# A change to a kernel

A Trainium2 kernel in raw Bass. Each change is traced through the code before it is run; then its result is given, and at the end why.

## The inputs

From the reference program:

~~~python
D_MODEL = 1024
BATCH = 1
SEQ = 256
DEPTH = 2
HGRN_HEADS = 8
HGRN_EXPAND = 128
HGRN_VDIM = 128
HGRN_KEY_WIDTH = HGRN_HEADS * HGRN_EXPAND
HGRN_VAL_WIDTH = HGRN_HEADS * HGRN_VDIM
HGRN_SCALE = HGRN_EXPAND ** -0.5
CHUNK = 64
F_MIN = 1e-6
CONV_CH = D_MODEL
CONV_K = 3
D_FF = 2816
N_EXPERTS = 8
TOP_K = 2
EPS = 1e-6
N_DENSE = (DEPTH + 1) // 2
N_MOE = DEPTH // 2
IN_SPLITS = (HGRN_KEY_WIDTH, HGRN_KEY_WIDTH, HGRN_VAL_WIDTH, HGRN_VAL_WIDTH,
             CONV_CH, CONV_CH, CONV_CH, D_MODEL, D_MODEL)
IN_WIDTH = sum(IN_SPLITS)
DEPTH_2 = 4
N_MIXERS = 3
N_HYENA = (DEPTH_2 + 2) // 3
N_ATTN = (DEPTH_2 + 1) // 3
N_POOL = DEPTH_2 // 3
HY_ORDER = 2
HY_SHORT = 3
HY_EMB = 33
HY_BANDS = (HY_EMB - 1) // 2
HY_FW = 64
HY_INNER = 2
HY_TARGET = 1e-2
HY_FAST_PCT = 0.3
HY_SLOW_PCT = 1.5
HY_MIN_DECAY = math.log(HY_TARGET) / HY_SLOW_PCT
HY_MAX_DECAY = math.log(HY_TARGET) / HY_FAST_PCT
HEAD_DIM = 64
N_HEADS = D_MODEL // HEAD_DIM
N_KV = N_HEADS // 4
WINDOW = 128
def setup_inputs(seed=0):
    out = dict(first_inputs(seed))
    for name, value in second_inputs(seed + 1).items():
        if name != "x":
            out[name + "_2"] = value
    return out
def setup_inputs(seed=0):
    import zlib
    import numpy as np
    out = dict(_drawn_inputs(seed))
    spreads = {}
    factors = {'lower_bounds': 3.55,
     'norm_mix_2': 2.992,
     'hy_b_in_2': 4.079,
     'hy_conv_b_2': 3.91,
     'hy_f_b1_2': 3.917,
     'hy_f_freq_2': 8.0,
     'at_q_gain_2': 8.0,
     'at_k_gain_2': 8.0,
     'at_sink_2': 8.0,
     'pl_b_2': 3.997,
     'pl_scale_2': 38.231,
     'norm_ffn_2': 4.029,
     'hy_b_out_2': 4.496,
     'rel_table_2': 3.459}
    for name, (base, spread) in spreads.items():
        noise = np.random.default_rng([zlib.crc32(name.encode()), seed]).standard_normal(out[name].shape)
        drawn = base * np.exp(spread * noise) if base else spread * noise
        out[name] = jnp.asarray(drawn.astype(out[name].dtype))
    for name, factor in factors.items():
        out[name] = (out[name] * factor).astype(out[name].dtype)
    return out
~~~

## The kernel

This version passes the check below. Parts that the changes do not touch are left out, as marked.

~~~python
import math
from contextlib import ExitStack, nullcontext
import numpy as np
import concourse.bass as bass
from concourse import mybir
F32 = mybir.dt.float32
F32R = mybir.dt.float32r
I32 = mybir.dt.int32
U8 = mybir.dt.uint8
ALU = mybir.AluOpType
ACT = mybir.ActivationFunctionType
AX = mybir.AxisListType
D = 1024
L = 256
T8 = 8
# ... lines 16 to 21 left out
BUF = 2048
# ... lines 23 to 33 left out
    at, out = 0, {}
# ... lines 35 to 50 left out
class Book:
    def __init__(self, sem):
        self.sem, self.when, self.bank_of, self.before = sem, {}, {}, {}
# ... lines 54 to 60 left out
    def up(self, name, *event):
        self.count[name] += 1
        if event:
            self.when[event] = (self.sem[name], self.count[name])
        return self.sem[name], 1
    def land(self, name, *event):
        self.count[name] += 16
        if event:
            self.when[event] = (self.sem[name], self.count[name])
        return self.sem[name], 16
    def note(self, name, *event):
        self.when[event] = (self.sem[name], self.count[name])
    def at(self, *event):
        assert event in self.when or self.counting, event
        return self.when.get(event) or (None, 0)
    def own(self, name):
        return self.sem[name], self.count[name]
# ... lines 78 to 82 left out
        self.before[group], self.owner[b] = self.owner[b], group
# ... lines 84 to 87 left out
class Blank:
# ... lines 89 to 91 left out
    reciprocal = memset = dma_start = wait_ge = copy_predicated = tensor_reduce = tensor_tensor_scan = op
# ... lines 93 to 97 left out
class Memory:
    def __init__(self, nc, ctx):
        def sb(name, shape, dt=F32):
# ... lines 101 to 106 stand in the diff
        self.par = sb("par", [128, 512])
        self.ident = sb("ident", [128, 128])
# ... lines 109 to 116 stand in the diff
        self.work = sb("work", [128, WORK])
        base = nc.sbuf_base - 4 * WORK
        def rounded(name, i, shape):
            return nc.alloc_sbuf_tensor_at(name, shape, F32R, offset=base + int(4 * BUF * i))
        self.OX = rounded("OX", 8, [128, 2, T8, L])
        self.CX = rounded("CX", 5, [128, 7, T8, L])[:, 0:7:6]
# ... lines 123 to 126 left out
        self.HXB = rounded("HXB", 6, [128, 2, T8, L])
        self.rs = sb("rs", [128, L])
# ... lines 129 to 133 left out
    def buf(self, i, n=1):
        return self.work[:, i * BUF:(i + n) * BUF]
    def buf8(self, i):
        return self.buf(i).rearrange("p (t n) -> p t n", t=T8)
    def col(self, name, i=0):
        c = COLS[name] + i
        return self.par[:, c:c + 1]
# ... lines 141 to 157 left out
        for part in (1, 0, 2, 4, 6, 5, 7, 3, 8):
# ... lines 159 to 182 left out
def sp_panels(e, k, m, panels, i0, i1):
    for i in range(i0, i1):
# ... lines 185 to 187 left out
        for off, kt, n, src in panels[i]:
            dst = m.raw[:, r, off:off + kt * n].rearrange("p (k n) -> p k n", k=kt)
            e.dma_start(dst, src).then_inc(*k.land(f"raw{r}", "raw", i))
def width(panel):
    off, kt, n, _ = panel[-1]
# ... lines 193 to 227 left out
    both = m.whi[:, i % NSPLIT, 0:kt * n], m.wlo[:, i % NRAW, 0:kt * n]
    return [w.rearrange("p (k n) -> p k n", k=kt) for w in both]
def pe_take(e, k, m, *group):
    b = k.bank(*group)
    if k.before[group]:
        e.wait_ge(*k.at("free", *k.before[group]))
    return m.psum[b]
# ... lines 235 to 238 left out
def ps(k, m, *group):
    return m.psum[k.bank_of.get(group, 0)]
# ... lines 241 to 262 left out
def pe_sums(e, k, m, s, c0, n):
    o = ps(k, m, "sum", s)
    for c in range(c0, c0 + n):
        e.wait_ge(*k.at("sq", s, c))
        i = e.matmul(o[:, 0:L], m.ones[:, :], m.sq[:, c, :], start=c == 0, stop=c == 7)
    if c0 + n == 8:
        i.then_inc(*k.up("mm", "sums", s))
# ... lines 270 to 274 left out
def act_rstd(e, k, m, s, rstd):
    e.wait_ge(*k.at("sums", s))
    o = ps(k, m, "sum", s)
    e.activation(rstd, o[:, 0:L], ACT.Ln, bias=m.epst[:, 0:1], scale=1.0 / D).then_inc(*k.up("act", "free", "sum", s))
    e.wait_ge(*k.own("act"))
    e.activation(rstd, rstd, ACT.Exp, scale=-0.5).then_inc(*k.up("act", "rstd", s))
# ... lines 281 to 283 left out
def act_norm(e, k, m, s, h, rstd):
    act_rstd(e, k, m, s, rstd)
    for c in range(T8):
        e.wait_ge(*k.at("h", s, c))
        e.activation(m.HX[:, 0, c, :], h[:, c, :], ACT.Copy).then_inc(*k.up("act", "hh", s, c))
def dve_scale(e, k, m, s, c, h, rstd, gain):
    e.wait_ge(*k.at("rstd", s))
    e.wait_ge(*k.at("x", s, c))
    e.scalar_tensor_tensor(h[:, c, :], m.X[:, c, :], gain(c), rstd, ALU.mult, ALU.mult).then_inc(*k.up("dve", "h", s, c))
def low_part(e, k, m, s, c, h, engine):
    e.wait_ge(*k.at("hh", s, c))
    hi = m.HX[:, 0, c, :].bitcast(F32)
    e.tensor_tensor(m.HX[:, 1, c, :], h[:, c, :], hi, ALU.subtract).then_inc(*k.up(engine, "hx", s, c))
def dve_norm(e, k, m, s, h, rstd, gain):
    for c in range(T8 + 1):
        if c < T8:
            dve_scale(e, k, m, s, c, h, rstd, gain)
        if c >= 1 and (c - 1) % 3 != 2:
            low_part(e, k, m, s, c - 1, h, "dve")
def pool_norm(e, k, m, s, h):
    for c in (2, 5):
        low_part(e, k, m, s, c, h, "pool")
def act_ahead(e, k, m, s, c0, n, nxt):
    if nxt:
        dst, gain = nxt
# ... lines 309 to 314 left out
        dst, gain = nxt
# ... lines 316 to 353 left out
        half = slice(64 * h, 64 * h + 64)
# ... lines 355 to 373 left out
    l0, l1 = lo[:, 0:8], lo[:, 8:16]
# ... lines 375 to 419 left out
    for i, (name, half) in enumerate(STEPS):
# ... lines 421 to 434 left out
    S, G, V = m.buf(7), m.buf(0), m.buf(4)
# ... lines 436 to 493 left out
        e.activation(x, x, ACT.Sigmoid, scale=-1.0).then_inc(*k.up("act", "curve", s, "f", j))
# ... lines 495 to 508 left out
    for i, (name, half) in enumerate(STEPS):
# ... lines 510 to 554 left out
                e.activation(m.buf(6)[:, pv], ps(k, m, "on", s, hp)[:, :], ACT.Ln, bias=m.epst[:, 0:1], scale=1.0 / 128).then_inc(
                    *k.up("act", "free", "on", s, hp))
# ... lines 557 to 597 left out
    for i, (name, half) in enumerate(STEPS):
# ... lines 599 to 648 left out
        ga, gb = m.buf(10)[:, j * 512:j * 512 + 512], m.buf(1)[:, j * 512:j * 512 + 512]
# ... lines 650 to 667 left out
        o, cc = m.buf8(5)[:, c, :], m.buf8(6)[:, c, :]
# ... lines 669 to 688 left out
    n, lo, up, (pv, gv, qv, kv) = level_views(m, i)
# ... lines 690 to 723 left out
def pe_ffn(e, k, m, s, last, after=None, sums=True):
# ... lines 725 to 753 left out
def act_ffn(e, k, m, panels, s, last, nxt, after=None, sums=True):
# ... lines 755 to 768 left out
        for part in range(3):
# ... lines 770 to 778 left out
def dve_ffn(e, k, m, panels, s, last, nxt, after=None):
# ... lines 780 to 796 left out
        for part in range(3):
# ... lines 798 to 810 left out
    zt, fwt, fwi, hx, u, n, bias4 = feature_views(m)
# ... lines 812 to 820 left out
        src = ((a["hy_f_b1_2"][f], 0), (a["hy_f_bi_2"][f, 0], 1), (a["hy_f_bi_2"][f, 1], 2), (a["hy_f_freq_2"][f], 3))
# ... lines 822 to 825 left out
    zt, fwt, fwi, hx, u, n, bias4 = feature_views(m)
# ... lines 827 to 835 left out
    zt, fwt, fwi, hx, u, n, bias4 = feature_views(m)
# ... lines 837 to 853 left out
    zt, fwt, fwi, hx, u, n, bias4 = feature_views(m)
# ... lines 855 to 888 left out
        for c4 in range(2):
# ... lines 890 to 939 left out
def pe_expert_block(e, k, m, o, G, i, j, *event):
    n, kt = (512, 4) if j < 5 else (256, 8)
    xs = slice(i * 128, i * 128 + 128)
    for half in range(8 // kt):
# ... lines 944 to 971 left out
        for part in range(2):
# ... lines 973 to 981 left out
def pe_scatter(e, k, m, v, s, p):
    e.wait_ge(*k.at("y", s, 2 * p + 1))
    e.wait_ge(*k.at("free", "sgt", s, p))
    for c2 in range(4):
        o = pe_take(e, k, m, "back", s, p, c2)
        for c in range(2):
            ch = 2 * c2 + c
# ... lines 989 to 991 left out
        mm.then_inc(*k.up("mm", "back", s, p, c2))
def act_moe(e, k, m, a, panels, s, last):
    v = moe_views(m)
    e.wait_ge(*k.at("x", last, 0))
    e.dma_start(v["rw"], a["router_w"][0].rearrange("(k p) e -> p k e", p=128)).then_inc(*k.land("misc_in"))
    e.dma_start(v["iota"], a["c_iota"][0, :].partition_broadcast(128)).then_inc(*k.land("misc_in"))
    e.dma_start(v["upper"], a["c_upper"]).then_inc(*k.land("misc_in", "moe consts"))
    act_rstd(e, k, m, last, m.buf(9)[:, 0:L])
    for j in range(2):
        for c4 in range(2):
            e.wait_ge(*k.at("ht", s, j, c4))
            hi = v["TX"][0][:, j, c4 * 512:c4 * 512 + 512]
            e.activation(hi, ps(k, m, "ht", s, j, c4)[:, :], ACT.Copy).then_inc(*k.up("act", "txh", s, j, c4))
    e.wait_ge(*k.at("ex", s))
    e.activation(v["ex"], v["ex"], ACT.Exp).then_inc(*k.up("act", "exp", s))
# ... lines 1007 to 1012 stand in the diff
                if half == (1 if j < 5 else 0):
# ... lines 1014 to 1017 left out
                    elif x:
# ... lines 1019 to 1033 left out
            e.activation(v["Y"][:, i, c * 512:c * 512 + 512], ps(k, m, "ey", s, x, c)[:, :], ACT.Copy).then_inc(
                *k.up("act", "free", "ey", s, x, c))
        k.note("act", "y", s, x)
def act_turn_hidden(e, k, m, s, x, j):
# ... lines 1038 to 1041 left out
    src = ps(k, m, "tr", s, x, j)[:, 0:n].rearrange("p (a n) -> p a n", n=128)
# ... lines 1043 to 1049 left out
        e.activation(G[:, t, :, :], ps(k, m, "ga", s, p, t)[:, :].rearrange("p (a n) -> p a n", a=2), ACT.Copy).then_inc(
            *k.up("act", "free", "ga", s, p, t))
# ... lines 1052 to 1057 left out
def dve_moe(e, k, m, panels, s, last, gain):
# ... lines 1059 to 1062 left out
    for j in range(2):
        for c4 in range(2):
            e.wait_ge(*k.at("txh", s, j, c4))
            cs = slice(c4 * 512, c4 * 512 + 512)
# ... lines 1067 to 1141 left out
def dve_turn_hidden(e, k, m, s, x, j):
    e.wait_ge(*k.at("hidh", s, x, j))
    n = hidden_width(j)
    src = ps(k, m, "tr", s, x, j)[:, 0:n].rearrange("p (a n) -> p a n", n=128)
# ... lines 1146 to 1157 left out
def dve_scatter(e, k, m, s, p):
    for c2 in range(4):
        x = m.X[:, 2 * c2:2 * c2 + 2, :]
        e.wait_ge(*k.at("back", s, p, c2))
        e.tensor_tensor(x, x, ps(k, m, "back", s, p, c2)[:, :].rearrange("p (a n) -> p a n", a=2), ALU.add).then_inc(
            *k.up("dve", "free", "back", s, p, c2))
def pool_numbers(e, k, m, s, last):
    io = moe_views(m)["io"]
    e.wait_ge(*k.at("rstd", last))
    for x in range(8):
# ... lines 1168 to 1176 stand in the diff
        for j in range(11):
            for half in range(2):
                if x or j:
                    e.wait_ge(*k.at("o half", x - (j == 0), 14 if j == 0 else j - 1, half))
                to, name = crowded_weights(m, half, 8), "o_w3" if half else "o_w1"
                if j < 10:
                    for k4 in range(2):
                        src = panels[4 * (j // 2) + 2 * half + k4].rearrange("p (k n) -> p k n", k=4)
                        e.dma_start(to[:, 4 * k4:4 * k4 + 4, :], src[:, :, 256 * (j % 2):256 * (j % 2) + 256]).then_inc(
                            *k.land(name, "o in", x, j, half))
                else:
                    e.dma_start(to, panels[20 + half].rearrange("p (k n) -> p k n", k=8)).then_inc(
                        *k.land(name, "o in", x, j, half))
        for j in range(4):
            for n, (k0, k1) in enumerate(((0, 8), (8, 16), (16, 22))):
# ... lines 1192 to 1197 left out
                for k2 in range(k0 // 2, k1 // 2):
                    src = panels[22 + k2].rearrange("p (k n) -> p k n", k=2)
                    e.dma_start(crowded_weights(m, 0, k1 - k0)[:, 2 * k2 - k0:2 * k2 - k0 + 2, :],
                                src[:, :, 256 * j:256 * j + 256]).then_inc(*k.land("o_w1", "o y in", x, j, n))
def pe_crowded(e, k, m):
    gb, hid, so, part = crowded_views(m)
# ... lines 1204 to 1241 left out
def act_crowded(e, k, m):
    gb, hid, so, part = crowded_views(m)
# ... lines 1244 to 1252 left out
def dve_crowded(e, k, m):
    gb, hid, so, part = crowded_views(m)
# ... lines 1255 to 1258 left out
    for x in range(8):
        for j in range(11):
            e.wait_ge(*k.at("o sil", x, j))
            e.wait_ge(*k.at("o half", x, j, 1))
            if x:
                e.wait_ge(*k.at("o half", x - 1, 14, 0))
            e.tensor_tensor(hid[:, 2 * j:2 * j + 2, :], so, m.psum[2 * (j % 2) + 1][:, :], ALU.mult).then_inc(*k.up("o_dve", "o hid", x, j))
        for j in range(4):
            e.wait_ge(*k.at("o y", x, j, 2))
            for c in range(2):
                e.wait_ge(*k.own("o_dve"))
                e.tensor_tensor(part, m.psum[4 + 2 * (j % 2) + c][:, 0:L], gb[:, x, :], ALU.mult).then_inc(*k.up("o_dve"))
                e.wait_ge(*k.own("o_dve"))
                X = m.X[:, 2 * j + c, :]
                e.tensor_tensor(X, X, part, ALU.add).then_inc(*k.up("o_dve", "o x", x, j))
def crowded(e, k, m, path, *args):
    for name in ("mm", "act", "dve", "pool"):
        e.wait_ge(*k.at("places filled", name))
    with e.If(e.value_load(m.over[0:1, 0:1], min_val=0, max_val=1) > 0):
        path(e, k, m, *args)
# ... lines 1279 to 1285 stand in the diff
        rows = m.buf((0, 9, 10, 11)[c // 7])[:, 0:7 * (L + 2)].rearrange("p (t n) -> p t n", t=7)
        out.append(rows[:, c % 7, :])
# ... lines 1288 to 1386 stand in the diff
        o = ps(k, m, "g", s, "in", j)
        for i in range(2):
            c = 2 * j + i
# ... lines 1390 to 1442 stand in the diff
        for i in range(2):
# ... lines 1444 to 1489 stand in the diff
    for j in range(4):
        dve_panel(e, k, m, panels)
        e.wait_ge(*k.at("g", s, "out", j))
        o = ps(k, m, "g", s, "out", j)
        for i in range(2):
            ch = 2 * j + i
            e.scalar_tensor_tensor(m.X[:, ch, :], o[:, i * L:(i + 1) * L], m.col("hy_b_out_2", 8 * f + ch), m.X[:, ch, :],
                                   ALU.add, ALU.add).then_inc(*k.up("dve", "x", s, ch))
        k.note("dve", "free", "g", s, "out", j)
# ... lines 1499 to 1528 stand in the diff
    return m.buf(7 + 2 * j, 2).rearrange("p (h n) -> p h n", h=16)
def attn_late(n):
# ... lines 1531 to 1534 left out
def pe_attn(e, k, m, s, last):
    Q, K, V = m.buf(0), m.buf(1), m.buf(2)
    def headnorms(names):
        for n in names:
            o = pe_take(e, k, m, "hn", s, n)
# ... lines 1540 to 1621 left out
        sl = slice(j * 512, j * 512 + 512)
# ... lines 1623 to 1664 left out
        cs = slice(16 * j + 4 * g, 16 * j + 4 * g + 4)
# ... lines 1666 to 1737 left out
        cs = slice(16 * j + 4 * g, 16 * j + 4 * g + 4)
# ... lines 1739 to 1786 left out
def act_pooling(e, k, m, a, panels, s, last, nxt):
# ... lines 1788 to 1790 left out
    cs = pool_sums(m)
# ... lines 1792 to 1800 left out
def dve_pooling(e, k, m, panels, s, last, gain, nxt):
# ... lines 1802 to 1805 left out
    one, cs, O = m.buf(3)[:, 512:512 + L], pool_sums(m), m.buf8(0)
# ... lines 1807 to 1830 left out
    for g in range(4):
        e.wait_ge(*k.at("g", s, "out", g))
        o = ps(k, m, "g", s, "out", g)
        for c in (2 * g, 2 * g + 1):
            e.tensor_scalar(m.buf8(1)[:, c, :], o[:, (c % 2) * L:(c % 2) * L + L], m.col("pl_b_2", c), m.col("pl_scale_2", c),
                            ALU.add, ALU.mult).then_inc(*k.up("dve", "free", "g", s, "out", g))
        e.wait_ge(*k.own("dve"))
        t = slice(2 * g, 2 * g + 2)
        e.tensor_tensor(m.X[:, t, :], m.X[:, t, :], m.buf8(1)[:, t, :], ALU.add).then_inc(*k.up("dve", "x", s, 2 * g + 1))
# ... lines 1840 to 1843 left out
def pool_pooling(e, k, m, s, last):
    e.wait_ge(*k.at("rstd", last))
# ... lines 1846 to 1859 stand in the diff
        e.wait_ge(*k.at("x", last, c))
    e.dma_start(out, m.X[:, :, :]).then_inc(*k.land("out_done", "out"))
# ... lines 1862 to 1870 left out
def pool_program(e, k, m, a):
# ... lines 1872 to 1874 left out
    pool_ffn(e, k, m, "ffn0")
    pool_hgrn(e, k, m, "hgrn1")
# ... lines 1877 to 1886 stand in the diff
def before_ffn(m, name, i):
    return m.HXB, lambda c: m.col(name, 8 * i + c)
def before_mixer(m, name, i):
    return m.HX, lambda c: m.col(name, 8 * i + c)
def act_program(e, k, m, a, panels):
    act_begin(e, k, m, a)
    act_feed(e, k, m, panels)
    act_hgrn(e, k, m, panels, "hgrn0", "x", 0, before_ffn(m, "norm_ffn", 0))
    def features(j):
# ... lines 1896 to 1902 stand in the diff
    act_moe(e, k, m, a, panels, "moe", "hgrn1")
# ... lines 1904 to 1912 stand in the diff
    act_attn(e, k, m, a, panels, "attn", "ffn1", before_ffn(m, "norm_ffn_2", 1))
# ... lines 1914 to 1919 stand in the diff
    dve_begin(e, k, m)
# ... lines 1921 to 1927 left out
    dve_moe(e, k, m, panels, "moe", "hgrn1", lambda c: m.col("norm_ffn", 8 + c))
    for c in range(T8):
        k.note("dve", "x", "moe", c)
# ... lines 1931 to 1943 stand in the diff
    pe_begin(e, k, m)
# ... lines 1945 to 1950 left out
    pe_moe(e, k, m, "moe", "hgrn1")
# ... lines 1952 to 1969 stand in the diff
        m = Memory(nc, ctx)
# ... lines 1971 to 2013 left out
def constants():
# ... lines 2015 to 2037 left out
    dec = np.exp(-pos * deltas[None, :]).astype(f)
    c["c_decay"] = np.ascontiguousarray(dec.reshape(2, 128, D).transpose(1, 0, 2))
    fr = np.linspace(1e-4, 15, 16, dtype=f)[None, :]
# ... lines 2041 to 2050 left out
    for half, w in enumerate((w1, w3)):
# ... lines 2052 to 2075 left out
~~~

## The check

Each version is built for the chip and then run in the instruction-level simulator with its race detector on. The run must end, and the outputs must be finite and agree with the reference within bounds. A version can fail by a data race, a semaphore race, a deadlock, NaN or inf, wrong values, a read of memory that it has not written, or a refusal by the build. The simulator fills memory that was never written with NaN and refuses most reads of bytes that still belong to an earlier tile.

## Change 1, to the kernel above

~~~diff
--- before.py
+++ after.py
@@ -101,6 +101,7 @@
             return ctx.enter_context(nc.sbuf_tensor(name, shape, dt))
         self.X = sb("X", [128, T8, L])
         self.HX = sb("HX", [128, 2, T8, L], F32R)
+        self.HXP = nc.alloc_sbuf_tensor_at("HXP", [128, 2 * BUF], F32, offset=nc.sbuf_base - 8 * BUF)
         self.raw = sb("raw", [128, NRAW, BUF])
         self.wlo = nc.alloc_sbuf_tensor_at("wlo", [128, NRAW, BUF], F32R, offset=nc.sbuf_base - 4 * NRAW * BUF)
         self.whi = sb("whi", [128, NSPLIT, BUF], F32R)
@@ -109,8 +110,8 @@
         self.ones = sb("ones", [128, 128])
         self.pairones = sb("pairones", [128, 128])
         self.masks = sb("masks", [128, 8, 128], U8)
-        self.epst = sb("epst", [128, 1])
-        self.lbt = sb("lbt", [128, 48])
+        self.lbt = sb("lbt", [128, 56])
+        self.epst = self.lbt[:, 34:35]
         self.small = sb("small", [128, 256])
         self.qkg = sb("qkg", [128, 2])
         self.hsb = sb("hsb", [128, L])
@@ -1007,6 +1008,8 @@
     act_gather(e, k, m, v, s, 0)
     for x in range(8):
         p, i = divmod(x, 2)
+        if x == 6:
+            act_hyena_loads(e, k, m, a, 0, ("ga", s, 3, 7), ("gt free", s, 2))
         for j in range(6):
             for half in range(4 if j < 5 else 2):
                 act_panel(e, k, m, panels)
@@ -1168,9 +1171,9 @@
         e.memset(io[:, :, x:x + 1], float(x - 16)).then_inc(*k.up("pool", "numbers", s))
 def crowded_views(m):
     hid = m.buf(0, 3)[:, 0:22 * L].rearrange("p (t n) -> p t n", n=L)
-    return m.buf8(5), hid, m.buf(6)[:, 0:512], m.buf(8)[:, 0:L]
+    return m.buf8(3), hid, m.buf(9)[:, 0:512], m.buf(8)[:, 0:L]
 def crowded_weights(m, half, kt):
-    return m.buf(3 + half)[:, 0:kt * 256].rearrange("p (k n) -> p k n", k=kt)
+    return m.buf(5 + half)[:, 0:kt * 256].rearrange("p (k n) -> p k n", k=kt)
 def sp_crowded(e, k, m, a):
     for x in range(8):
         panels = a["c_experts"][x]
@@ -1279,7 +1282,8 @@
         e.wait_ge(*k.at("o end", "o_mm"))
         e.wait_ge(*k.at("o end", "o_act"))
         e.wait_ge(*k.at("o end", "o_dve"))
-KR, KI, FW, BW = (7, 2), (8, 1), (1, 9), (2, 10)
+FW, BW, EVEN, ODD, KR, KI = (1, 9), (2, 10), (6, 11), (5, 4), (7, 2), (8, 1)
+DECAY = (4, 8)
 def pads(m):
     out = []
     for c in range(24):
@@ -1288,99 +1292,143 @@
     return out
 def dft_view(m):
     return m.buf(3).rearrange("p (m k n) -> p m k n", m=4, k=2)
-def act_hyena_loads(e, k, m, a, f):
-    e.dma_start(m.buf(8).rearrange("p (j n) -> p j n", j=2), a["c_decay"]).then_inc(*k.land("hy_in"))
-    e.dma_start(m.buf(6, 2)[64 * f:64 * f + 64, :], a["hy_f_w3_2"][f]).then_inc(*k.land("hy_in", "hy_in", f))
-def pe_hyena(e, k, m, s, last, f):
-    pe_sums(e, k, m, last, 6, 2)
-    dft = dft_view(m)
-    hs, fw3 = m.hsb[64 * f:64 * f + 64, :], m.buf(6, 2)[64 * f:64 * f + 64, :]
+def filter_rows(m, f):
+    half = slice(64 * f, 64 * f + 64)
+    return m.hsb[half, :], m.small[half, :], m.HXP[half, :]
+def scale_columns(m, o_):
+    return m.lbt[:, 36 + 8 * o_:44 + 8 * o_]
+def act_hyena_loads(e, k, m, a, f, *free):
+    for event in free:
+        e.wait_ge(*k.at(*event))
+    e.dma_start(filter_rows(m, f)[2], a["hy_f_w3_2"][f]).then_inc(*k.land("hy_in"))
+    e.dma_start(m.buf(DECAY[f]).rearrange("p (j n) -> p j n", j=2), a["c_decay"]).then_inc(*k.land("hy_in", "hy_in", f))
+def act_dft_load(e, k, m, a, s):
+    e.dma_start(dft_view(m), a["c_dft"]).then_inc(*k.land("misc_in", "dft", s))
+def pe_filters(e, k, m, s, f, o_):
+    hs, hb, fw3 = filter_rows(m, f)
     e.wait_ge(*k.at("hy_in", f))
     e.wait_ge(*k.at("sin", 2))
+    for d, x in ((0, hs), (1, hb)):
+        if d:
+            e.wait_ge(*k.at("backward", s))
+        for j in range(2):
+            for c in range(2):
+                o = pe_take(e, k, m, "fil", s, o_, d, j, c)
+                cc = d * 2048 + o_ * 1024 + c * 512
+                e.matmul(o[:, :], x[:, j * 128:j * 128 + 128], fw3[:, cc:cc + 512], start=True, stop=True).then_inc(
+                    *k.up("mm", "fil", s, o_, d, j, c))
+def pe_spectra(e, k, m, s, last):
+    dft = dft_view(m)
+    e.wait_ge(*k.at("dft", s))
     for o_ in range(2):
-        for d in range(2):
-            for j in range(2):
-                for c in range(2):
-                    o = pe_take(e, k, m, "fil", s, o_, d, j, c)
-                    cc = d * 2048 + o_ * 1024 + c * 512
-                    e.matmul(o[:, :], hs[:, j * 128:j * 128 + 128], fw3[:, cc:cc + 512], start=True, stop=True).then_inc(
-                        *k.up("mm", "fil", s, o_, d, j, c))
-    for o_ in range(2):
-        for c in range(2):
-            o = pe_take(e, k, m, "l1", s, o_, c)
-            e.wait_ge(*k.at("abs", s, o_))
-            e.matmul(o[:, :], m.ones[:, :], m.buf(11)[:, c * 512:c * 512 + 512], start=True, stop=True).then_inc(
-                *k.up("mm", "l1", s, o_, c))
-        for part, src in ((0, m.buf(11)), (1, m.buf(FW[o_]))):
-            e.wait_ge(*k.at("even" if part == 0 else "odd", s, o_))
-            if part == 0:
-                e.wait_ge(*k.at("dft", s))
-            for fr in range(2):
-                for c in range(2):
+        for part, src in ((0, m.buf(EVEN[o_])), (1, m.buf(ODD[o_]))):
+            for c in range(2):
+                e.wait_ge(*k.at("odd" if part else "even", s, o_, c))
+                for fr in range(2):
                     o = pe_take(e, k, m, "spec", s, o_, part, fr, c)
                     for j in range(2):
                         mm = e.matmul(o[:, :], dft[:, part, j, fr * 128:fr * 128 + 128],
                                       src[:, j * 1024 + c * 512:j * 1024 + c * 512 + 512], start=j == 0, stop=j == 1)
                     mm.then_inc(*k.up("mm", "spec", s, o_, part, fr, c))
+        o = pe_take(e, k, m, "l1", s, o_)
+        e.wait_ge(*k.at("abs", s, o_))
+        for ch in range(8):
+            mm = e.matmul(o[:, ch:ch + 1], m.buf(FW[o_])[:, ch * 128:ch * 128 + 128], m.ones[:, 0:1], start=True, stop=True)
+        mm.then_inc(*k.up("mm", "l1", s, o_))
+def pe_turn_z(e, k, m, s, o_, c):
+    z = m.buf8(6)
+    if o_ == 0:
+        e.wait_ge(*k.at("cv", s, 20 + 3 * c))
+    else:
+        e.wait_ge(*k.at("z", s, 0, 2 * c + 1))
+    for j in range(2):
+        o = pe_take(e, k, m, "zt", s, o_, j, c)
+        for i in range(4):
+            mm = e.transpose(o[:, i * 128:i * 128 + 128], z[:, 4 * c + i, j * 128:j * 128 + 128], m.ident[:, :])
+        mm.then_inc(*k.up("mm", "zt", s, o_, j, c))
+def pe_forward(e, k, m, s, o_, c):
+    dft = dft_view(m)
+    e.wait_ge(*k.at("free", "zt", s, o_, 1, c))
+    for fr in range(2):
+        for part in range(2):
+            o = pe_take(e, k, m, "zf", s, o_, fr, c, part)
+            for j in range(2):
+                mm = e.matmul(o[:, :], dft[:, part, j, fr * 128:fr * 128 + 128],
+                              m.buf(0)[:, j * 1024 + c * 512:j * 1024 + c * 512 + 512], start=j == 0, stop=j == 1)
+            mm.then_inc(*k.up("mm", "zf", s, o_, fr, c, part))
+def pe_back(e, k, m, s, o_, c):
+    dft = dft_view(m)
+    Y = (m.buf(9), m.buf(10))
+    e.wait_ge(*k.at("Y part", s, o_, 2 * c + 1, 1))
+    for c2 in (2 * c, 2 * c + 1):
+        o = pe_take(e, k, m, "zi", s, o_, c2)
+        for i in range(2):
+            ch = 2 * c2 + i
+            for n4 in range(4):
+                fr, part = divmod(n4, 2)
+                mm = e.matmul(o[:, i * L:(i + 1) * L], Y[part][:, fr * 1024 + ch * 128:fr * 1024 + ch * 128 + 128],
+                              dft[:, 2 + part, fr, :], start=n4 == 0, stop=n4 == 3)
+        mm.then_inc(*k.up("mm", "zi", s, o_, c2))
+def pe_hyena(e, k, m, s, last):
+    pe_spectra(e, k, m, s, last)
     k.release("sum", last)
     pe_gemm(e, k, m, s, "in", m.HX, range(12), fresh=("hx", last))
-    z = m.buf8(6)
-    for o_ in range(2):
-        if o_ == 0:
-            e.wait_ge(*k.at("cv", s, 23))
-        for j in range(2):
-            for c4 in range(2):
-                o = pe_take(e, k, m, "zt", s, o_, j, c4)
-                if o_ == 1 and j == 0:
-                    e.wait_ge(*k.at("z", s, 0, 2 * c4 + 1))
-                for c in range(4):
-                    mm = e.transpose(o[:, c * 128:c * 128 + 128], z[:, 4 * c4 + c, j * 128:j * 128 + 128], m.ident[:, :])
-                mm.then_inc(*k.up("mm", "zt", s, o_, j, c4))
-        e.wait_ge(*k.at("free", "zt", s, o_, 1, 1))
-        for fr in range(2):
-            for c in range(2):
-                for part in range(2):
-                    o = pe_take(e, k, m, "zf", s, o_, fr, c, part)
-                    for j in range(2):
-                        mm = e.matmul(o[:, :], dft[:, part, j, fr * 128:fr * 128 + 128],
-                                      m.buf(0)[:, j * 1024 + c * 512:j * 1024 + c * 512 + 512], start=j == 0, stop=j == 1)
-                    mm.then_inc(*k.up("mm", "zf", s, o_, fr, c, part))
-        e.wait_ge(*k.at("Y", s, o_))
-        Y = (m.buf(9), m.buf(10))
-        for c2 in range(4):
-            o = pe_take(e, k, m, "zi", s, o_, c2)
-            for i in range(2):
-                ch = 2 * c2 + i
-                for n4 in range(4):
-                    fr, part = divmod(n4, 2)
-                    mm = e.matmul(o[:, i * L:(i + 1) * L], Y[part][:, fr * 1024 + ch * 128:fr * 1024 + ch * 128 + 128],
-                                  dft[:, 2 + part, fr, :], start=n4 == 0, stop=n4 == 3)
-            mm.then_inc(*k.up("mm", "zi", s, o_, c2))
+    pe_turn_z(e, k, m, s, 0, 0)
+    pe_turn_z(e, k, m, s, 0, 1)
+    pe_forward(e, k, m, s, 0, 0)
+    pe_forward(e, k, m, s, 0, 1)
+    pe_back(e, k, m, s, 0, 0)
+    pe_back(e, k, m, s, 0, 1)
+    pe_turn_z(e, k, m, s, 1, 0)
+    pe_forward(e, k, m, s, 1, 0)
+    pe_turn_z(e, k, m, s, 1, 1)
+    pe_forward(e, k, m, s, 1, 1)
+    pe_back(e, k, m, s, 1, 0)
+    pe_back(e, k, m, s, 1, 1)
     pe_hold(e, k, m, "sum", s)
     pe_gemm(e, k, m, s, "out", m.HX, range(4), fresh=("zx", s),
             after=lambda j: pe_sums(e, k, m, s, 2 * j - 2, 2) if j else None)
+def act_absolute(e, k, m, s, o_):
+    for b in (FW[o_], BW[o_]):
+        e.wait_ge(*k.at("odd", s, o_, 1))
+        e.activation(m.buf(b), m.buf(b), ACT.Abs).then_inc(*k.up("act", "absolute", s, b))
+def act_spectrum(e, k, m, s, o_, part):
+    dst = m.buf((KI if part else KR)[o_])
+    if o_:
+        e.wait_ge(*k.at("l1", s, 0))
+    for c in range(2):
+        for fr in range(2):
+            e.wait_ge(*k.at("spec", s, o_, part, fr, c))
+            e.activation(dst[:, fr * 1024 + c * 512:fr * 1024 + c * 512 + 512], ps(k, m, "spec", s, o_, part, fr, c)[:, :], ACT.Copy).then_inc(
+                *k.up("act", "free", "spec", s, o_, part, fr, c))
+def act_turn_z(e, k, m, s, f, o_, c):
+    for j in range(2):
+        e.wait_ge(*k.at("zt", s, o_, j, c))
+        if o_ == 0:
+            e.wait_ge(*k.at("cv", s, 23))
+        else:
+            e.wait_ge(*k.at("zf", s, 0, 1, c, 1))
+        e.activation(m.buf(0)[:, j * 1024 + c * 512:j * 1024 + c * 512 + 512], ps(k, m, "zt", s, o_, j, c)[:, :],
+                     ACT.Copy).then_inc(*k.up("act", "free", "zt", s, o_, j, c))
+def act_bias_z(e, k, m, s, f, o_, c):
+    z = m.buf8(6)
+    e.wait_ge(*k.at("zt", s, o_, 1, c))
+    for ch in range(4 * c, 4 * c + 4):
+        e.activation(z[:, ch, :], z[:, ch, :], ACT.Copy, scale=m.col("hy_f_bias_2", 16 * f + 8 * o_ + ch)).then_inc(
+            *k.up("act", "zb", s, o_, ch))
 def act_hyena(e, k, m, a, panels, s, last, f, nxt):
-    e.wait_ge(*k.at("x", last, 0))
-    e.dma_start(dft_view(m), a["c_dft"]).then_inc(*k.land("misc_in", "dft", s))
-    for o_ in range(2):
-        e.wait_ge(*k.at("made", s, o_))
-        if o_ == 1:
-            e.wait_ge(*k.at("spec", s, 0, 0, 1, 1))
-        e.activation(m.buf(11), m.buf(FW[o_]), ACT.Abs).then_inc(*k.up("act"))
-        if o_ == 0:
-            e.wait_ge(*k.at("made", s, 1))
-        e.activation(m.buf(5 if o_ else 7), m.buf(BW[o_]), ACT.Abs).then_inc(*k.up("act", "absolute", s, o_))
-        rn = m.buf(0)[:, 1024 * o_:1024 * o_ + 1024]
-        for c in range(2):
-            e.wait_ge(*k.at("l1", s, o_, c))
-            e.activation(rn[:, c * 512:c * 512 + 512], ps(k, m, "l1", s, o_, c)[:, :], ACT.Ln).then_inc(
-                *k.up("act", "free", "l1", s, o_, c))
-        e.wait_ge(*k.own("act"))
-        e.activation(rn, rn, ACT.Exp, scale=-1.0).then_inc(*k.up("act", "rn", s, o_))
-    act_norm(e, k, m, last, m.buf8(5), m.buf(4)[:, 0:L])
+    act_rstd(e, k, m, last, m.rs[:, :])
+    act_absolute(e, k, m, s, 0)
+    act_spectrum(e, k, m, s, 0, 0)
+    act_absolute(e, k, m, s, 1)
+    act_spectrum(e, k, m, s, 0, 1)
+    for c in range(T8):
+        e.wait_ge(*k.at("h", last, c))
+        e.activation(m.HX[:, 0, c, :], m.buf8(0)[:, c, :], ACT.Copy).then_inc(*k.up("act", "hh", last, c))
+    act_spectrum(e, k, m, s, 1, 0)
+    act_spectrum(e, k, m, s, 1, 1)
     pp = pads(m)
-    e.wait_ge(*k.at("spec", s, 1, 1, 1, 1))
-    e.wait_ge(*k.at("free", "spec", s, 1, 1, 1, 1))
+    e.wait_ge(*k.at("l1", s, 1))
     for j in range(12):
         act_panel(e, k, m, panels)
         e.wait_ge(*k.at("g", s, "in", j))
@@ -1390,53 +1438,91 @@
             e.activation(pp[c][:, 1:L + 1], o[:, i * L:(i + 1) * L], ACT.Identity, bias=m.col("hy_b_in_2", 24 * f + c)).then_inc(
                 *k.up("act", "pp", s, c))
         k.note("act", "free", "g", s, "in", j)
-    for o_ in range(2):
-        for j in range(2):
-            for c4 in range(2):
-                e.wait_ge(*k.at("zt", s, o_, j, c4))
-                if o_ == 0:
-                    e.wait_ge(*k.at("cv", s, 23))
-                e.activation(m.buf(0)[:, j * 1024 + c4 * 512:j * 1024 + c4 * 512 + 512], ps(k, m, "zt", s, o_, j, c4)[:, :],
-                             ACT.Copy).then_inc(*k.up("act", "free", "zt", s, o_, j, c4))
+        e.wait_ge(*k.at("pads", s))
+        e.wait_ge(*k.own("act"))
+        for i in range(2):
+            c = 2 * j + i
+            e.activation(m.buf8(4 + c // 8)[:, c % 8, :], pp[c][:, 0:L], ACT.Identity, bias=m.col("hy_conv_b_2", 24 * f + c),
+                         scale=m.col("hy_conv_w_2", 72 * f + c)).then_inc(*k.up("act", "tap", s, c))
+    act_turn_z(e, k, m, s, f, 0, 0)
+    act_turn_z(e, k, m, s, f, 0, 1)
+    act_bias_z(e, k, m, s, f, 0, 0)
+    act_bias_z(e, k, m, s, f, 0, 1)
+    for c in range(2):
+        act_turn_z(e, k, m, s, f, 1, c)
+        act_bias_z(e, k, m, s, f, 1, c)
     for c in range(8):
         e.wait_ge(*k.at("z", s, 1, c // 2))
         act_high(e, k, m, m.HX[:, 0, c, :], m.buf8(6)[:, c, :], "zh", s, c)
     for j in range(4):
         act_panel(e, k, m, panels)
         act_ahead(e, k, m, s, 2 * j, 2, nxt)
+def dve_filters(e, k, m, s, f, o_):
+    dec = m.buf(DECAY[f]).rearrange("p (j n) -> p j n", j=2)
+    for d, b in ((0, FW[o_]), (1, BW[o_])):
+        for j in range(2):
+            for c in range(2):
+                e.wait_ge(*k.at("fil", s, o_, d, j, c))
+                e.tensor_tensor(m.buf(b)[:, j * 1024 + c * 512:j * 1024 + c * 512 + 512], ps(k, m, "fil", s, o_, d, j, c)[:, :],
+                                dec[:, j, c * 512:c * 512 + 512], ALU.mult).then_inc(*k.up("dve", "free", "fil", s, o_, d, j, c))
+def dve_halves(e, k, m, s, last, o_):
+    fw, bw, even, odd = (m.buf(b[o_]).rearrange("p (j n) -> p j n", j=2) for b in (FW, BW, EVEN, ODD))
+    e.wait_ge(*k.own("dve"))
+    if o_:
+        e.wait_ge(*k.at("sums", last))
+    for dst, op, name in ((even, ALU.add, "even"), (odd, ALU.subtract, "odd")):
+        for c in range(2):
+            cs = slice(512 * c, 512 * c + 512)
+            e.tensor_tensor(dst[:, :, cs], fw[:, :, cs], bw[:, :, cs], op).then_inc(*k.up("dve", name, s, o_, c))
+def dve_norm_alone(e, k, m, s, h, rstd, gain):
+    for c in range(T8 + 1):
+        if c < T8:
+            dve_scale(e, k, m, s, c, h, rstd, gain)
+        if c:
+            low_part(e, k, m, s, c - 1, h, "dve")
+def dve_spectrum(e, k, m, s, o_, c):
+    for fr in range(2):
+        n = 2 * c + fr
+        sl = slice(fr * 1024 + c * 512, fr * 1024 + c * 512 + 512)
+        kr, ki = m.buf(KR[o_])[:, sl], m.buf(KI[o_])[:, sl]
+        yr, yi, m0, m1 = products(m, n, sl)
+        e.wait_ge(*k.at("zf", s, o_, fr, c, 1))
+        re, im = (ps(k, m, "zf", s, o_, fr, c, part)[:, :] for part in range(2))
+        if n >= 2:
+            e.wait_ge(*k.at("Y part", s, o_, n - 2, 1))
+        elif o_:
+            e.wait_ge(*k.at("Y part", s, 0, n + 2, 1))
+        if o_:
+            e.wait_ge(*k.at("zi", s, 0, 2 * c + 1))
+        e.tensor_tensor(yr, re, kr, ALU.mult).then_inc(*k.up("dve"))
+        e.tensor_tensor(m0, im, ki, ALU.mult).then_inc(*k.up("dve", "products", s, o_, n, 0))
+        e.tensor_tensor(yi, re, ki, ALU.mult).then_inc(*k.up("dve", "free", "zf", s, o_, fr, c, 0))
+        e.tensor_tensor(m1, im, kr, ALU.mult).then_inc(*k.up("dve", "free", "zf", s, o_, fr, c, 1))
+        k.note("dve", "products", s, o_, n, 1)
+def products(m, n, sl):
+    x = m.buf(11)[:, 1024 * (n % 2):1024 * (n % 2) + 1024]
+    return m.buf(9)[:, sl], m.buf(10)[:, sl], x[:, 0:512], x[:, 512:1024]
+def dve_back(e, k, m, s, o_, c):
+    z, gate, rn = m.buf8(6), m.buf8(4 + o_), scale_columns(m, o_)
+    for c2 in (2 * c, 2 * c + 1):
+        e.wait_ge(*k.at("zi", s, o_, c2))
+        o = ps(k, m, "zi", s, o_, c2)
+        for i in range(2):
+            ch = 2 * c2 + i
+            e.wait_ge(*k.at("zb", s, o_, ch))
+            e.scalar_tensor_tensor(z[:, ch, :], o[:, i * L:(i + 1) * L], rn[:, ch:ch + 1], z[:, ch, :], ALU.mult, ALU.add).then_inc(
+                *k.up("dve"))
+        k.note("dve", "free", "zi", s, o_, c2)
+        e.wait_ge(*k.own("dve"))
+        zz = z[:, 2 * c2:2 * c2 + 2, :]
+        e.tensor_tensor(zz, zz, gate[:, 2 * c2:2 * c2 + 2, :], ALU.mult).then_inc(*k.up("dve", "z", s, o_, c2))
 def dve_hyena(e, k, m, panels, s, last, f, gain, nxt):
-    dec = m.buf(8).rearrange("p (j n) -> p j n", j=2)
+    dve_halves(e, k, m, s, last, 0)
+    dve_halves(e, k, m, s, last, 1)
+    dve_norm_alone(e, k, m, last, m.buf8(0), m.rs[:, :], gain)
     for o_ in range(2):
-        for d, dst in ((0, m.buf(FW[o_])), (1, m.buf(BW[o_]))):
-            for j in range(2):
-                for c in range(2):
-                    e.wait_ge(*k.at("fil", s, o_, d, j, c))
-                    e.tensor_tensor(dst[:, j * 1024 + c * 512:j * 1024 + c * 512 + 512], ps(k, m, "fil", s, o_, d, j, c)[:, :],
-                                    dec[:, j, c * 512:c * 512 + 512], ALU.mult).then_inc(*k.up("dve", "free", "fil", s, o_, d, j, c))
-        k.note("dve", "decayed", s, o_)
-    for o_ in range(2):
-        A, B = m.buf(11)[:, 0:1024], m.buf(5 if o_ else 7)[:, 0:1024]
-        e.wait_ge(*k.at("absolute", s, o_))
-        e.tensor_tensor(A, A, m.buf(11)[:, 1024:2048], ALU.add).then_inc(*k.up("dve"))
-        e.tensor_tensor(B, B, m.buf(5 if o_ else 7)[:, 1024:2048], ALU.add).then_inc(*k.up("dve"))
-        e.wait_ge(*k.own("dve"))
-        e.tensor_tensor(A, A, B, ALU.add).then_inc(*k.up("dve", "abs", s, o_))
-        e.wait_ge(*k.at("l1", s, o_, 1))
-        e.wait_ge(*k.at("made", s, o_))
-        e.tensor_tensor(m.buf(11), m.buf(FW[o_]), m.buf(BW[o_]), ALU.add).then_inc(*k.up("dve", "even", s, o_))
-        e.wait_ge(*k.own("dve"))
-        e.tensor_tensor(m.buf(FW[o_]), m.buf(FW[o_]), m.buf(BW[o_]), ALU.subtract).then_inc(*k.up("dve", "odd", s, o_))
-        for part, dst in ((0, m.buf(KR[o_])), (1, m.buf(KI[o_]))):
-            e.wait_ge(*k.at("rn", s, o_))
-            if o_ == 1 and part == 1:
-                e.wait_ge(*k.at("spec", s, 0, 1, 1, 1))
-            for fr in range(2):
-                for c in range(2):
-                    e.wait_ge(*k.at("spec", s, o_, part, fr, c))
-                    e.tensor_tensor(dst[:, fr * 1024 + c * 512:fr * 1024 + c * 512 + 512], ps(k, m, "spec", s, o_, part, fr, c)[:, :],
-                                    m.buf(0)[:, 1024 * o_ + c * 512:1024 * o_ + c * 512 + 512], ALU.mult).then_inc(
-                        *k.up("dve", "free", "spec", s, o_, part, fr, c))
-    dve_norm(e, k, m, last, m.buf8(5), m.buf(4)[:, 0:L], gain)
+        e.wait_ge(*k.at("l1", s, o_))
+        e.reciprocal(scale_columns(m, o_), ps(k, m, "l1", s, o_)[:, 0:8]).then_inc(*k.up("dve", "free", "l1", s, o_))
     pp = pads(m)
     for j in range(12):
         dve_panel(e, k, m, panels)
@@ -1444,46 +1530,16 @@
             c = 2 * j + i
             o = m.buf8(4 + c // 8)[:, c % 8, :]
             w = [m.col("hy_conv_w_2", (f * 3 + t) * 24 + c) for t in range(3)]
-            e.wait_ge(*k.at("pp", s, 2 * j + 1))
-            e.wait_ge(*k.at("pads", s))
-            e.tensor_scalar(o, pp[c][:, 0:L], w[0], m.col("hy_conv_b_2", 24 * f + c), ALU.mult, ALU.add).then_inc(*k.up("dve"))
-            e.wait_ge(*k.own("dve"))
+            e.wait_ge(*k.at("tap", s, c))
             e.scalar_tensor_tensor(o, pp[c][:, 1:L + 1], w[1], o, ALU.mult, ALU.add).then_inc(*k.up("dve"))
             e.wait_ge(*k.own("dve"))
             e.scalar_tensor_tensor(o, pp[c][:, 2:L + 2], w[2], o, ALU.mult, ALU.add).then_inc(*k.up("dve", "cv", s, c))
+    for o_ in range(2):
+        dve_spectrum(e, k, m, s, o_, 0)
+        dve_spectrum(e, k, m, s, o_, 1)
+        dve_back(e, k, m, s, o_, 0)
+        dve_back(e, k, m, s, o_, 1)
     z = m.buf8(6)
-    for o_ in range(2):
-        gate = m.buf8(4 + o_)
-        n = 0
-        for fr in range(2):
-            for c in range(2):
-                sl = slice(fr * 1024 + c * 512, fr * 1024 + c * 512 + 512)
-                kr, ki = m.buf(KR[o_])[:, sl], m.buf(KI[o_])[:, sl]
-                yr, yi = m.buf(9)[:, sl], m.buf(10)[:, sl]
-                m0, m1 = m.buf(11)[:, 0:512], m.buf(11)[:, 512:1024]
-                e.wait_ge(*k.at("zf", s, o_, fr, c, 1))
-                re, im = (ps(k, m, "zf", s, o_, fr, c, part)[:, :] for part in range(2))
-                if n:
-                    e.wait_ge(*k.at("Y part", s, o_, n - 1, 1))
-                elif o_:
-                    e.wait_ge(*k.at("zi", s, 0, 3))
-                e.tensor_tensor(yr, re, kr, ALU.mult).then_inc(*k.up("dve"))
-                e.tensor_tensor(m0, im, ki, ALU.mult).then_inc(*k.up("dve", "products", s, o_, n, 0))
-                e.tensor_tensor(yi, re, ki, ALU.mult).then_inc(*k.up("dve", "free", "zf", s, o_, fr, c, 0))
-                e.tensor_tensor(m1, im, kr, ALU.mult).then_inc(*k.up("dve", "free", "zf", s, o_, fr, c, 1))
-                k.note("dve", "products", s, o_, n, 1)
-                n += 1
-        for c2 in range(4):
-            e.wait_ge(*k.at("zi", s, o_, c2))
-            o = ps(k, m, "zi", s, o_, c2)
-            for i in range(2):
-                ch = 2 * c2 + i
-                e.scalar_tensor_tensor(z[:, ch, :], z[:, ch, :], m.col("hy_f_bias_2", 16 * f + 8 * o_ + ch),
-                                       o[:, i * L:(i + 1) * L], ALU.mult, ALU.add).then_inc(*k.up("dve"))
-            k.note("dve", "free", "zi", s, o_, c2)
-            e.wait_ge(*k.own("dve"))
-            zz = z[:, 2 * c2:2 * c2 + 2, :]
-            e.tensor_tensor(zz, zz, gate[:, 2 * c2:2 * c2 + 2, :], ALU.mult).then_inc(*k.up("dve", "z", s, o_, c2))
     for c in range(8):
         e.wait_ge(*k.at("zh", s, c))
         dve_low(e, k, m, m.HX[:, 1, c, :], z[:, c, :], m.HX[:, 0, c, :], "zx", s, c)
@@ -1499,30 +1555,33 @@
         if j:
             dve_ahead(e, k, m, s, 2 * j - 2, 2, nxt)
     dve_ahead(e, k, m, s, 6, 2, nxt)
+def pool_backward(e, k, m, s):
+    e.wait_ge(*k.at("sin", 2))
+    e.tensor_copy(m.small[:, :], m.hsb[:, :]).then_inc(*k.up("pool"))
+    e.wait_ge(*k.own("pool"))
+    e.memset(m.small[:, 0:1], 0.0).then_inc(*k.up("pool", "backward", s))
 def pool_hyena(e, k, m, s, last):
     for o_ in range(2):
-        e.wait_ge(*k.at("decayed", s, o_))
-        e.memset(m.buf(BW[o_])[0:1, 0:1024], 0.0).then_inc(*k.up("pool", "made", s, o_))
-    pool_norm(e, k, m, last, m.buf8(5))
-    e.wait_ge(*k.at("free", "spec", s, 1, 1, 1, 1))
-    e.wait_ge(*k.at("spec", s, 1, 1, 1, 1))
+        A, B = m.buf(FW[o_]), m.buf(BW[o_])
+        e.wait_ge(*k.at("absolute", s, BW[o_]))
+        e.tensor_tensor(A[:, 0:1024], A[:, 0:1024], A[:, 1024:2048], ALU.add).then_inc(*k.up("pool"))
+        e.tensor_tensor(B[:, 0:1024], B[:, 0:1024], B[:, 1024:2048], ALU.add).then_inc(*k.up("pool"))
+        e.wait_ge(*k.own("pool"))
+        e.tensor_tensor(A[:, 0:1024], A[:, 0:1024], B[:, 0:1024], ALU.add).then_inc(*k.up("pool", "abs", s, o_))
+    e.wait_ge(*k.at("l1", s, 1))
+    e.wait_ge(*k.at("hx", last, 7))
     for b in (0, 9, 10, 11):
         rows = m.buf(b)[:, 0:7 * (L + 2)].rearrange("p (t n) -> p t n", t=7)
         e.memset(rows[:, :, 0:1], 0.0).then_inc(*k.up("pool"))
         e.memset(rows[:, :, L + 1:L + 2], 0.0).then_inc(*k.up("pool", "pads", s))
     for o_ in range(2):
-        n = 0
-        for fr in range(2):
-            for c in range(2):
-                sl = slice(fr * 1024 + c * 512, fr * 1024 + c * 512 + 512)
-                yr, yi = m.buf(9)[:, sl], m.buf(10)[:, sl]
-                m0, m1 = m.buf(11)[:, 0:512], m.buf(11)[:, 512:1024]
-                e.wait_ge(*k.at("products", s, o_, n, 0))
-                e.tensor_tensor(yr, yr, m0, ALU.subtract).then_inc(*k.up("pool"))
-                e.wait_ge(*k.at("products", s, o_, n, 1))
-                e.tensor_tensor(yi, yi, m1, ALU.add).then_inc(*k.up("pool", "Y part", s, o_, n, 1))
-                n += 1
-        k.note("pool", "Y", s, o_)
+        for n in range(4):
+            c, fr = divmod(n, 2)
+            yr, yi, m0, m1 = products(m, n, slice(fr * 1024 + c * 512, fr * 1024 + c * 512 + 512))
+            e.wait_ge(*k.at("products", s, o_, n, 0))
+            e.tensor_tensor(yr, yr, m0, ALU.subtract).then_inc(*k.up("pool"))
+            e.wait_ge(*k.at("products", s, o_, n, 1))
+            e.tensor_tensor(yi, yi, m1, ALU.add).then_inc(*k.up("pool", "Y part", s, o_, n, 1))
 def attn_small(m):
     return [m.small[:, 16 + 32 * i:48 + 32 * i] for i in range(4)]
 def attn_scores(m, j):
@@ -1846,14 +1905,14 @@
     e.memset(m.buf(3)[:, 512:512 + L], 1.0).then_inc(*k.up("pool"))
     e.memset(pool_sums(m)[:, :, 0:R + 1], 0.0).then_inc(*k.up("pool", "edges zero", s))
 def act_final(e, k, m, s, last):
-    act_rstd(e, k, m, last, m.buf(4)[:, 0:L])
+    act_rstd(e, k, m, last, m.rs[:, :])
     for c in range(4):
         act_square(e, k, m, s, 2 * c, 2)
 def dve_final(e, k, m, s, last):
     for c in range(T8):
         e.wait_ge(*k.at("rstd", last))
         e.wait_ge(*k.at("sq", last, c))
-        e.scalar_tensor_tensor(m.X[:, c, :], m.X[:, c, :], m.col("final_norm", c), m.buf(4)[:, 0:L], ALU.mult, ALU.mult).then_inc(
+        e.scalar_tensor_tensor(m.X[:, c, :], m.X[:, c, :], m.col("final_norm", c), m.rs[:, :], ALU.mult, ALU.mult).then_inc(
             *k.up("dve", "x", s, c))
 def sp_end(e, k, m, out, last):
     for c in range(8):
@@ -1877,10 +1936,12 @@
     pool_numbers(e, k, m, "moe", "hgrn1")
     k.note("pool", "places filled", "pool")
     crowded(e, k, m, lambda *args: None)
+    pool_backward(e, k, m, "hy0")
     pool_hyena(e, k, m, "hy0", "final")
     pool_ffn(e, k, m, "ffn1")
     pool_ffn(e, k, m, "ffn2")
     pool_pooling(e, k, m, "pool", "ffn2")
+    pool_backward(e, k, m, "hy1")
     pool_ffn(e, k, m, "ffn3")
     pool_hyena(e, k, m, "hy1", "ffn3")
     pool_ffn(e, k, m, "ffn4")
@@ -1896,7 +1957,7 @@
         if j in FEATURE_TURNS:
             act_feature(e, k, m, FEATURE_TURNS[j])
     def loads(j):
-        if j == 10:
+        if j == 2:
             act_hyena_loads(e, k, m, a, 1)
     act_ffn(e, k, m, panels, "ffn0", "hgrn0", before_mixer(m, "norm_mix", 1), after=features)
     act_hgrn(e, k, m, panels, "hgrn1", "ffn0", 1, None)
@@ -1904,9 +1965,9 @@
     k.note("act", "places filled", "act")
     crowded(e, k, m, act_crowded)
     k.note("o_act", "o end", "o_act")
+    act_dft_load(e, k, m, a, "hy0")
     for c in range(4):
         act_square(e, k, m, "moe", 2 * c, 2)
-    act_hyena_loads(e, k, m, a, 0)
     act_final(e, k, m, "final", "moe")
     act_hyena(e, k, m, a, panels, "hy0", "final", 0, before_ffn(m, "norm_ffn_2", 0))
     act_ffn(e, k, m, panels, "ffn1", "hy0", before_mixer(m, "norm_mix_2", 1))
@@ -1914,6 +1975,8 @@
     act_ffn(e, k, m, panels, "ffn2", "attn", None)
     act_pooling(e, k, m, a, panels, "pool", "ffn2", before_ffn(m, "norm_ffn_2", 2))
     act_ffn(e, k, m, panels, "ffn3", "pool", None, after=loads)
+    e.wait_ge(*k.at("x", "ffn3", 0))
+    act_dft_load(e, k, m, a, "hy1")
     act_hyena(e, k, m, a, panels, "hy1", "ffn3", 1, before_ffn(m, "norm_ffn_2", 3))
     act_ffn(e, k, m, panels, "ffn4", "hy1", None, sums=False)
 def dve_program(e, k, m, panels):
@@ -1931,13 +1994,17 @@
     k.note("dve", "places filled", "dve")
     crowded(e, k, m, dve_crowded)
     k.note("o_dve", "o end", "o_dve")
+    dve_filters(e, k, m, "hy0", 0, 0)
     dve_final(e, k, m, "final", "moe")
+    dve_filters(e, k, m, "hy0", 0, 1)
     dve_hyena(e, k, m, panels, "hy0", "final", 0, lambda c: m.col("norm_mix_2", c), before_ffn(m, "norm_ffn_2", 0))
     dve_ffn(e, k, m, panels, "ffn1", "hy0", before_mixer(m, "norm_mix_2", 1))
     dve_attn(e, k, m, panels, "attn", "ffn1", before_ffn(m, "norm_ffn_2", 1))
     dve_ffn(e, k, m, panels, "ffn2", "attn", None)
     dve_pooling(e, k, m, panels, "pool", "ffn2", lambda c: m.col("norm_mix_2", 16 + c), before_ffn(m, "norm_ffn_2", 2))
     dve_ffn(e, k, m, panels, "ffn3", "pool", None)
+    dve_filters(e, k, m, "hy1", 1, 0)
+    dve_filters(e, k, m, "hy1", 1, 1)
     dve_hyena(e, k, m, panels, "hy1", "ffn3", 1, lambda c: m.col("norm_mix_2", 24 + c), before_ffn(m, "norm_ffn_2", 3))
     dve_ffn(e, k, m, panels, "ffn4", "hy1", None)
 def pe_program(e, k, m):
@@ -1952,18 +2019,23 @@
     k.note("mm", "places filled", "mm")
     crowded(e, k, m, pe_crowded)
     k.note("o_mm", "o end", "o_mm")
+    pe_filters(e, k, m, "hy0", 0, 0)
     pe_hold(e, k, m, "sum", "moe")
     pe_sums(e, k, m, "moe", 0, 8)
     k.release("sum", "moe")
+    pe_filters(e, k, m, "hy0", 0, 1)
     pe_hold(e, k, m, "sum", "final")
-    pe_sums(e, k, m, "final", 0, 6)
-    pe_hyena(e, k, m, "hy0", "final", 0)
+    pe_sums(e, k, m, "final", 0, 8)
+    pe_hyena(e, k, m, "hy0", "final")
     pe_ffn(e, k, m, "ffn1", "hy0")
     pe_attn(e, k, m, "attn", "ffn1")
     pe_ffn(e, k, m, "ffn2", "attn")
     pe_pooling(e, k, m, "pool", "ffn2")
     pe_ffn(e, k, m, "ffn3", "pool")
-    pe_hyena(e, k, m, "hy1", "ffn3", 1)
+    pe_filters(e, k, m, "hy1", 1, 0)
+    pe_sums(e, k, m, "ffn3", 6, 2)
+    pe_filters(e, k, m, "hy1", 1, 1)
+    pe_hyena(e, k, m, "hy1", "ffn3")
     pe_ffn(e, k, m, "ffn4", "hy1", sums=False)
 def build(nc, a, out):
     with ExitStack() as ctx:
~~~

### Trace

1. Hunks in order.
- Memory: `HXP`, F32 [128, 4096], over the allocation of `HX`. `epst` becomes column 34 of `lbt`, now 56 wide.
- `act_moe`: at x == 6, `act_hyena_loads` behind "ga" and "gt free".
- Crowded path: gate to buf 3, weights to 5 and 6, `so` to 9.
- Hyena: new map FW/BW/EVEN/ODD/KR/KI, `DECAY` (4, 8), and functions per engine. Filters leave `pe_hyena`. The L1 norm becomes a column in `lbt[36:52]`.
- Convolution: the first tap goes to ScalarE.
- Pool: `pool_backward` fills `small`; the absolute sums are folded on Pool.
- Final norm: `rs` replaces buf 4.
- Programs: filter and DFT calls are moved, and `pe_sums(final)` takes all 8.

2. Alias size. `HX` has 2·8·256 = 4096 elements, 16384 bytes; `sbuf_base - 8*BUF` is 16384 bytes back. `HXP` coincides with it exactly. `lbt` grows 32 bytes and one tensor goes, so space is not at issue. `scale_columns` ends at 36+16 = 52 < 56. The other users of `lbt` and the writer of `epst` are left out.

3. Load for hy0. Can the DMA into `HX` rows 0:64 and buf 4 hit live data? It waits `("ga", s, 3, 7)` and `("gt free", s, 2)`. The first is the last gather matmul. Could ScalarE wait here for work that it has yet to enable? Expert 6 needs gather 3 before its first hidden product, which points to gather 3 lying before this place. The producer of "gt free" and the gather calls are left out, so this stays open. Both DMAs use `hy_in`, and the event is noted after the second, at the full total 32; no partial count is trusted. The Trainium skill's DMA page makes only the full increment proof of landing, which this total is.

4. Load for hy1. At j == 2 of ffn3 it writes `HX` rows 64:128 and buf 8. ffn3's input is `HXB`, bufs 6 and 7. The pooling matmuls precede ffn3's on TensorE, whose matmuls complete in program order by the Trainium skill's tensor page. The ffn buffers are left out, but the old load already wrote buf 8 within ffn3.

5. `pool_backward`. It waits "sin" 2, copies `hsb` to `small`, waits its own count, then zeros column 0. Position 0 of the backward filter is thus 0, which equals the old `memset` of row 0 in BW. PE waits "backward" before d = 1. For hy0 the preceding `crowded` waits "places filled" of four engines, so moe's users of `small` are past. `attn_small` columns begin at 16; whatever holds columns 0:16 is left out, and `act_attn` takes `a`.

6. Filters. For f=1, `hs`, `hb` and `fw3` all start at partition 64, with K = 64, F32 on both sides. Eight banks of "fil" per o_ are freed by `dve_filters` in the same order d, j, c. hy0 places: PE has filters 0, sums moe, filters 1; DVE has filters 0, final, filters 1. The orders match. In hy1, `pe_sums(ffn3, 6, 2)` needs squares of x, which DVE writes before its filters. No cycle.

7. Map, o_ = 0: FW 1, BW 2, EVEN 6, ODD 5, KR 7, KI 8. o_ = 1: FW 9, BW 10, EVEN 11, ODD 4, KR 2, KI 1. ODD[1] = 4 is hy0's decay; its readers are DVE multiplies, closed by `e.wait_ge(*k.own("dve"))` in `dve_halves`. KI[0] = 8 is hy1's decay; "spec" follows "odd", which follows those multiplies. KR[1], KI[1] overwrite BW[0], FW[0]: their last readers are Pool's adds and PE's l1(0), closed by `e.wait_ge(*k.at("l1", s, 0))`.

8. Absolute values in place. Does Abs destroy fw before the subtraction reads it? `act_absolute` waits `("odd", s, o_, 1)`, the last of four DVE ops. Pool waits `("absolute", s, BW[o_])`, whose count includes FW. The l1 matmul has lhsT [128, 128] and ones[:, 0:1], giving the channel on the partition; eight single-shot starts in one bank use separate columns, and clearing bits leaves earlier data, as the Trainium skill's PSUM page says. Closed.

9. Bank cycle. Seven banks rotate beside the held sum. Spec(0) has 8, the eighth needing the first freed, by `act_spectrum(0,0)`, which needs only rstd and Abs. l1(0) is freed by DVE's reciprocal after `dve_norm_alone`, whose "hh" ScalarE gives before spectrum(1,0). Spec(1,1) reuses l1(0)'s bank; nothing before the reciprocal needs spec(1,1). l1(1) needs Abs(1), which is already issued. No cycle.

10. Norm and pads. h lies in buf 0, also pads. Pool's memsets wait l1(1) and `("hx", last, 7)`; "hx" 7 needs "hh" 7, so both readers are finished. pp writes of bufs 9, 10, 11 come after l1(1).

11. First tap. ScalarE waits pads and its own count, then writes o in bufs 4, 5, 6, whose EVEN/ODD readers ended before l1(1). Weight index 72f + c equals (3f+0)·24 + c. DVE waits "tap" c; column L+1 of the pad reaches it through ScalarE's wait on "pads". Each in-place DVE pair has an own wait between. Last trip c = 23 ends at "cv" 23.

12. Turns. PE chunk c = 0 waits cv 20, covering channels 16 to 19; c = 1 waits cv 23. ScalarE writes buf 0 after cv 23. DVE's first m0 over buf 11 waits zf, which comes after cv 23, so the pad reads are complete. `act_bias_z` waits zt j = 1, so both transposes have read z. For o_ = 1, `("z", s, 0, 2c+1)` and `("zf", s, 0, 1, c, 1)` guard z and buf 0.

13. Products. n = 0, 1 use the two halves of buf 11; n = 2 waits Y part 0, n = 3 waits 1. For o_ = 1, n = 0 waits Y part(0, 2) and n = 1 waits (0, 3). Y slices for c are read by zi 2c, 2c+1; DVE waits `("zi", s, 0, 2 * c + 1)`. PE waits Y part 2c+1. Pool's n maps to (c, fr), the same as DVE's. Closed.

14. Values. y = IDFT(raw K·Z)·(1/l1) + bias·z, then the gate; scaling after a linear transform equals the old scaling before it. One PSUM tensor input per DVE op: `o` with z from SBUF. The reciprocal reads PSUM and writes SBUF; its pointer use comes after many own waits. Legal.

15. `rs`. The final rstd is rewritten in `act_hyena` after sums("final"), which need the squares of x("final") that DVE wrote while reading `rs`. Closed.

16. DFT load for hy0 writes buf 3. `crowded` ends with waits on "o end", and its start covers all moe engines; the crowded gate in buf 3 is past too. hy1 keeps the wait on x(ffn3, 0). Whether the crowded path reads `HX` is left out; whether that branch runs is not shown.

17. Weighing. The printed lines show no fault. The riskiest access is the early load into `HX` and buf 4, closed by the waits `("ga", s, 3, 7)` and `("gt free", s, 2)` as far as visible; if it fails, a hang or wrong data would follow. In hyena the riskiest is KR[1]/KI[1] over the filters, closed by `("l1", s, 0)`. The forecast is a pass.

Verdict before the run: it passes the check (chance of passing: 73 in 100).

### Result

The version passed the check. It also gave the right result on a Trainium2 chip.

## Why change 1 passed

A near version failed with a data race:

~~~text
RaceCondition: Serialization hazard (Pool instruction with Q7 core 4 writing SBUF partitions 64-79 then Pool instruction with Q7 core 0 writing SBUF partitions 64-79): the earlier instruction is Pool instruction #148 and engine Pool is only synchronized with Pool instructions through #146 when the current instruction issues; two Q7 cores both reading, or both writing, the same 16 SBUF partitions at the same time can corrupt data and hang the Pool engine (seen on trn2 hardware). Make the Pool engine wait for the earlier instruction's completion before it issues the current one.
Earlier instruction:
[cut]
~~~

From that version to this one:

~~~diff
--- before.py
+++ after.py
@@ -1556,10 +1556,9 @@
             dve_ahead(e, k, m, s, 2 * j - 2, 2, nxt)
     dve_ahead(e, k, m, s, 6, 2, nxt)
-def pool_backward(e, k, m, s, f):
-    hs, hb, fw3 = filter_rows(m, f)
+def pool_backward(e, k, m, s):
     e.wait_ge(*k.at("sin", 2))
-    e.tensor_copy(hb, hs).then_inc(*k.up("pool"))
+    e.tensor_copy(m.small[:, :], m.hsb[:, :]).then_inc(*k.up("pool"))
     e.wait_ge(*k.own("pool"))
-    e.memset(hb[:, 0:1], 0.0).then_inc(*k.up("pool", "backward", s))
+    e.memset(m.small[:, 0:1], 0.0).then_inc(*k.up("pool", "backward", s))
 def pool_hyena(e, k, m, s, last):
     for o_ in range(2):
@@ -1938,10 +1937,10 @@
     k.note("pool", "places filled", "pool")
     crowded(e, k, m, lambda *args: None)
-    pool_backward(e, k, m, "hy0", 0)
+    pool_backward(e, k, m, "hy0")
     pool_hyena(e, k, m, "hy0", "final")
     pool_ffn(e, k, m, "ffn1")
     pool_ffn(e, k, m, "ffn2")
     pool_pooling(e, k, m, "pool", "ffn2")
-    pool_backward(e, k, m, "hy1", 1)
+    pool_backward(e, k, m, "hy1")
     pool_ffn(e, k, m, "ffn3")
     pool_hyena(e, k, m, "hy1", "ffn3")
~~~

The easiest place to break was a Pool write that starts at partition 64. The present version has `e.tensor_copy(m.small[:, :], m.hsb[:, :])`, on all 128 partitions from partition 0. Pool core 4 therefore serves partitions 64-79 in it, as in any other full-height Pool operand.

The near version wrote `hb`, a slice `64 * f:64 * f + 64`. In the "hy1" call f is 1, so cores are counted from partition 64 and core 0 writes 64-79. The message names this pair: core 4 writing 64-79 in #148, then core 0 writing the same rows, with Pool synchronized only through #146. `pool_backward` directly follows `pool_pooling`, so #148 is likely its last memset, the one noted "edges zero". `e.wait_ge(*k.at("sin", 2))` orders nothing against it.

The deciding rule comes from the message and the settled core map. The Trainium skill's GPSIMD page agrees that consecutive Pool instructions are no barrier between cores. With start 0, each core meets its own 16 partitions again and no wait is needed against this hazard. Copying both halves is harmless: PE reads only `m.small[half, :]`. The inner `e.wait_ge(*k.own("pool"))` orders the copy before the memset.

The trace in hindsight. The forecast was right, but no step closed the real risk. Step 5 checked the order and value of `pool_backward` and never asked which core serves which partition. Step 17 ranked the early load and KR[1]/KI[1] highest instead.

Step 6 is false in "Eight banks of "fil" per o_": 2·2·2 is eight groups, and in hy1 a sum is held, so by step 9's own count seven banks rotate.

Steps 3, 4, 5 and 16 rested on left-out lines: "gt free" and the gather calls, the ffn buffers, columns 0:16 of `small`, and whether the crowded path uses `HX`. The passing run settles steps 3, 4 and 5 for the simulator. Whether it took the crowded branch is not shown.

To carry over. When a Pool instruction gets an operand starting at a partition other than 0, count its cores from that start and look for a completion wait on the preceding Pool instructions that touch the same 16-partition groups.
